# A change to a kernel

A Trainium2 kernel in raw Bass. Each change is traced through the code before it is run; then its result is given, and at the end why.

## The inputs

From the reference program:

~~~python
D_MODEL = 1024
BATCH = 1
SEQ = 256
DEPTH = 2
DEC_BATCH = 1
DEC_SEQ = 1024
PAST_LEN = 256
GRID_W = 64
N_EVEN = (DEPTH + 1) // 2
N_ODD = DEPTH // 2
A_WIDTH = D_MODEL // 2
A_GROUPS = 4
A_GROUP_DIM = A_WIDTH // A_GROUPS
CHUNK = 128
B_HEADS = 4
B_DK = (D_MODEL // 2) // B_HEADS
B_DV = (D_MODEL // 2) // B_HEADS
RET_CHUNK = 128
ROPE_BASE = 10000.0
ROPE_PAIRS_AXIS = B_DK // 4
POOL_WINDOWS = (2, 4, 8, 16)
POOL_GROUPS = len(POOL_WINDOWS)
POOL_DIM = D_MODEL // POOL_GROUPS
D_FF = 4 * D_MODEL
EPS = 1e-6
QK_W = B_HEADS * B_DK
V_W = B_HEADS * B_DV
IN_SPLITS = (A_WIDTH, 2 * A_WIDTH, 2 * A_WIDTH + QK_W, 2 * A_WIDTH + 2 * QK_W,
             2 * A_WIDTH + 2 * QK_W + V_W, 2 * A_WIDTH + 2 * QK_W + 2 * V_W)
IN_WIDTH = 2 * A_WIDTH + 2 * QK_W + 3 * V_W
OUT_WIDTH = A_WIDTH + V_W
kernel_name = "hybrid_gmlp_retention_pool_diffusion_step"
_drawn_inputs = setup_inputs
def setup_inputs(seed: int = 0) -> dict:
    key = jax.random.key(seed)
    ks = jax.random.split(key, 24)
    f32 = jnp.float32
    nrm = lambda k, shape, s: jax.random.normal(k, shape, f32) * s
    gammas = 1.0 - 2.0 ** (-5.0 - jnp.arange(B_HEADS, dtype=f32))
    decay_base = jnp.log(-jnp.log(gammas))
    return {
        "x_prompt": nrm(ks[0], (BATCH, SEQ, D_MODEL), 1.0),
        "x_sample": nrm(ks[1], (DEC_BATCH, DEC_SEQ, D_MODEL), 1.0),
        "state_ret": nrm(ks[2], (DEC_BATCH, N_EVEN, 2, B_HEADS, B_DK, B_DV), 0.5),
        "c": nrm(ks[3], (DEC_BATCH, D_MODEL), 1.0),
        "c_ctx": nrm(ks[4], (D_MODEL,), 1.0),
        "ada_w": nrm(ks[5], (DEPTH, D_MODEL, 6 * D_MODEL), 0.5 * D_MODEL ** -0.5),
        "ada_b": nrm(ks[6], (DEPTH, 6 * D_MODEL), 0.01),
        "norm_mix": 1.0 + nrm(ks[7], (DEPTH, D_MODEL), 0.05),
        "norm_mlp": 1.0 + nrm(ks[8], (DEPTH, D_MODEL), 0.05),
        "mlp_w1": nrm(ks[9], (DEPTH, D_MODEL, D_FF), D_MODEL ** -0.5),
        "mlp_w2": nrm(ks[10], (DEPTH, D_FF, D_MODEL), D_FF ** -0.5),
        "ev_w_in": nrm(ks[11], (N_EVEN, D_MODEL, IN_WIDTH), D_MODEL ** -0.5),
        "ev_w_s": nrm(ks[12], (N_EVEN, A_GROUPS, CHUNK, CHUNK), CHUNK ** -0.5),
        "ev_b_s": 1.0 + nrm(ks[13], (N_EVEN, A_GROUPS, CHUNK), 0.1),
        "ev_vnorm": 1.0 + nrm(ks[14], (N_EVEN, A_GROUPS, A_GROUP_DIM), 0.05),
        "ev_decay": decay_base[None, None, :] + nrm(ks[15], (N_EVEN, 2, B_HEADS), 0.1),
        "ev_w_out": nrm(ks[16], (N_EVEN, OUT_WIDTH, D_MODEL), OUT_WIDTH ** -0.5),
        "od_w_pool": nrm(ks[17], (N_ODD, POOL_GROUPS, POOL_DIM, POOL_DIM), POOL_DIM ** -0.5),
        "od_pool_scale": 1.0 + nrm(ks[18], (N_ODD, D_MODEL), 0.1),
        "final_norm": 1.0 + nrm(ks[19], (D_MODEL,), 0.05),
    }
def setup_inputs(seed=0):
    import zlib
    import numpy as np
    out = dict(_drawn_inputs(seed))
    spreads = {}
    factors = {'ev_b_s': 3.946,
     'ev_vnorm': 7.988,
     'state_ret': 2.749,
     'norm_mlp': 2.959,
     'od_pool_scale': 3.259}
    for name, (base, spread) in spreads.items():
        noise = np.random.default_rng([zlib.crc32(name.encode()), seed]).standard_normal(out[name].shape)
        drawn = base * np.exp(spread * noise) if base else spread * noise
        out[name] = __import__('jax').numpy.asarray(drawn.astype(out[name].dtype))
    for name, factor in factors.items():
        out[name] = (out[name] * factor).astype(out[name].dtype)
    return out
~~~

## The kernel

This version passes the check below. Parts that the changes do not touch are left out, as marked.

~~~python
import numpy as np
import concourse.bass as bass
from concourse import mybir
F32 = mybir.dt.float32
F32R = mybir.dt.float32r
ALU = mybir.AluOpType
ACT = mybir.ActivationFunctionType
P = 128
D = 1024
DT = D // P
SAMPLE, PROMPT = 1024, 256
T = SAMPLE + PROMPT
NT = T // P
NS = SAMPLE // P
HEADS = 4
HW = HEADS * P
F = 4096
UC = 256
NCH = F // UC
HT = UC // P
NMOD = 6 * DT
# ... lines 22 to 24 left out
PW = SAMPLE + PROMPT + 4 * PADW
TB = [(0, 512, 1), (512, 512, 1), (1024, 256, 0)]
# ... lines 27 to 34 stand in the diff
U_OUT = N_IN
N_OUT = D // UC
U_MLP = [U_OUT + N_OUT, U_OUT + N_OUT + 2 * NCH + 1]
# ... lines 38 to 45 stand in the diff
def add_numbers(order):
# ... lines 47 to 54 left out
ADDS = [add_numbers(o) for o in NORM_ORDER]
# ... lines 56 to 61 left out
def after(eng, sem, n):
    if isinstance(n, int) and n <= 0:
        return
    eng.wait_ge(sem, n)
def build(nc, ctx, x_prompt, x_sample, state_ret, c, c_ctx, ada_w, ada_b, norm_mix, norm_mlp, mlp_w1, mlp_w2,
          ev_w_in, ev_w_s, ev_b_s, ev_vnorm, ev_decay, ev_w_out, od_w_pool, od_pool_scale, final_norm,
          small_const, pos_const, rope_const, y_prompt, y_sample, new_state):
    KB = 1024
    base = (nc.sbuf_base + 31) // 32 * 32
    def at(name, kb, shape, dt=F32):
        return nc.alloc_sbuf_tensor_at(name, shape, dt, offset=base + int(kb * KB))
    A_H, A_L, A_X, A_M, A_E, A_R0, A_R1, A_ST, A_AD, A_C = 0, 40, 80, 120, 140, 160, 176, 192, 200, 204
    hH = at("hH", A_H, [P, DT, T], F32R)
    hL = at("hL", A_L, [P, DT, T], F32R)
    X = at("X", A_X, [P, DT, T])
    midH = at("midH", A_M, [P, HT, T], F32R)
    midL = at("midL", A_M + 10, [P, HT, T], F32R)
    ringH = [at(f"ringH{i}", a, [P, 2048], F32R) for i, a in enumerate((A_R0, A_R1))]
    ringL = [at(f"ringL{i}", a + 8, [P, 2048], F32R) for i, a in enumerate((A_R0, A_R1))]
    stage = at("stage", A_ST, [P, 2048])
# ... lines 82 to 86 left out
    ada0 = [at(f"ada0_{i}", a, [P, DT, UC]) for i, a in enumerate([A_L + 8 * j for j in range(5)]
                                                                   + [A_M, A_M + 8, A_R1])]
# ... lines 89 to 94 stand in the diff
    ga = [at(f"ga{i}", A_E + 4 + 2 * i, [P, 512]) for i in range(2)]
    gaH = [at(f"gaH{i}", A_E + 8 + 2 * i, [P, 512], F32R) for i in range(2)]
# ... lines 97 to 99 left out
    qk = at("qk", A_X, [P, 2 * HEADS, T])
    rope = at("rope", A_M, [P, 2, SAMPLE])
    swap = [at(f"swap{i}", A_M + 8 + 4 * i, [P, SAMPLE]) for i in range(2)]
# ... lines 103 to 111 left out
    off = [A_C]
    def small(name, shape):
        n = int(np.prod(shape[1:])) * 4
        t = at(name, off[0], shape)
        off[0] += ((n + 31) // 32 * 32) / KB
        return t
    csm = small("csm", [P, P + 2 + 64])
    ident = csm[:, 0:P]
# ... lines 120 to 122 left out
    sc2 = small("sc2", [P, DT, 2])
    mod = small("mod", [P, 2, NMOD, 2])
    gain = [small(f"gain{q}", [P, DT, 2]) for q in range(4)]
    gpool = small("gpool", [P, DT, 2])
    eps_t = small("eps_t", [P, 1])
    dec = small("dec", [P, 8])
# ... lines 129 to 153 stand in the diff
    g_dram = nc.dram_tensor("gate_spill", [4, P, NT, UC], F32, kind="Internal").ap()
# ... lines 155 to 162 left out
            x_prompt[0].rearrange("(n p) d -> p n d", p=P)]
# ... lines 164 to 175 stand in the diff
    in_mm, in_ev, ws_in, ws_mm, ws_ev = sem("in_mm"), sem("in_ev"), sem("ws_in"), sem("ws_mm"), sem("ws_ev")
    v_bn, v_stat, v_sd, v_rstd, v_norm = sem("v_bn"), sem("v_stat"), sem("v_sd"), sem("v_rstd"), sem("v_norm")
    sp_mm, t_ok, a_ok, a_hi, a_lo, a_spilled = (sem("sp_mm"), sem("t_ok"), sem("a_ok"), sem("a_hi"), sem("a_lo"),
                                                sem("a_spilled", 2))
    rope_in, swap_in, rot_s, rot_c, rot_ok, gate_out = (sem("rope_in"), sem("swap_in", 2), sem("rot_s"), sem("rot_c"),
                                                        sem("rot_ok"), sem("gate_out"))
    pos_in, tab_exp, tab_ok, state_in, zero_ok = sem("pos_in"), sem("tab_exp"), sem("tab_ok"), sem("state_in"), sem("zero_ok")
    s_out, s_back, a_pr, a_sum = sem("s_out", 2), sem("s_back", 2), sem("a_pr"), sem("a_sum")
    kt_mm, kx_ok, kv_mm, s_ok, new_out = sem("kt_mm"), sem("kx_ok"), sem("kv_mm"), sem("s_ok"), sem("new_out")
    sc_mm, pt_ok, qd_ok, y_mm, y_bn, y_stat = sem("sc_mm"), sem("pt_ok"), sem("qd_ok"), sem("y_mm"), sem("y_bn"), sem("y_stat")
# ... lines 186 to 196 left out
        t0, w, _ = TB[tb]
        return slice(t0, t0 + w)
    def pair_pass(out, w_hi_ap, w_lo_ap, m_hi_ap, m_lo_ap, first, last, weights_moving=False):
        if weights_moving:
            terms = ((m_hi_ap, w_hi_ap), (m_hi_ap, w_lo_ap), (m_lo_ap, w_hi_ap))
        else:
            terms = ((w_hi_ap, m_hi_ap), (w_hi_ap, m_lo_ap), (w_lo_ap, m_hi_ap))
        for n, (a, b) in enumerate(terms):
            mm = nc.tensor.matmul(out, a, b, start=first and n == 0, stop=last and n == 2)
        return mm
# ... lines 207 to 209 left out
        return (bank[6], bank[5], bank[4])[tb] if q in TURN else (bank[6], bank[0], bank[1])[tb]
# ... lines 211 to 214 left out
    def xn_done(tb, d):
        return ((xn_ok, xn_v)[d % 2], 4 * tb + d // 2 + 1)
    def xn_total(q):
# ... lines 218 to 224 stand in the diff
            return (out_mm, NTB * HT * (U - 2 - U_OUT + 1))
        if U == U_POOL:
# ... lines 227 to 232 left out
    def _(sp):
        def raw(U, view, split=DT):
            after(sp, w_lo, U)
            sp.dma_start(stage[:, :].rearrange("p (k n) -> p k n", k=split), view).then_inc(w_raw, 16)
        def raw_static(U):
            if U < U_OUT:
                raw(U, win_v[:, :, IN_UNITS[U][2]:IN_UNITS[U][2] + UC])
            elif U < U_MLP[0]:
                raw(U, wout_v[:, :, (U - U_OUT) * UC:(U - U_OUT + 1) * UC])
            elif U == U_POOL:
                raw(U, wpool_v)
            else:
                l = 1 if U > U_POOL else 0
                raw_mlp(l, (U - U_MLP[l]) // 2, (U - U_MLP[l]) % 2)
# ... lines 247 to 252 left out
        def ada_tile(n, l, col):
            after(sp, a_sum, n)
            sp.dma_start(ada_st[:, :, :], ada_v[l][:, :, bass.ds(col, P)]).then_inc(a_raw, 16)
        for tb in range(NTB):
            n0, n1 = TB[tb][0] // P, (TB[tb][0] + TB[tb][1]) // P
            sp.dma_start(xtok[:, n0:n1, :], x_in[tb]).then_inc(x_loaded[tb], 16)
        for i in range(8):
            sp.dma_start(ada0[i][:, :, :], ada_v[0][:, :, i * UC:(i + 1) * UC]).then_inc(ada0_in[i], 16)
        raw_static(0)
# ... lines 262 to 284 stand in the diff
                        sp.wait_ge(a_hi, i + 1)
# ... lines 286 to 288 left out
                if IN_UNITS[v][1] == 1:
                    sp.wait_ge(sp_mm, 2 * NTB * HT)
                    sp.dma_start(rope[:, :, :], rope_const).then_inc(rope_in, 16)
            if v == 8:
# ... lines 293 to 299 stand in the diff
                for d in range(2):
# ... lines 301 to 340 left out
        if 4 * 2 + 2 >= NT:
            sp.wait_ge(qd_ok, 16)
            sp.dma_start(X[:, :, cols(1)], x_dram[:, :, cols(1)]).then_inc(x_back, 16)
# ... lines 344 to 354 stand in the diff
            next1()
            ada_tile(n0 + 2, 1, col + 2 * P)
# ... lines 357 to 370 left out
    def _(act):
# ... lines 372 to 425 left out
        for i in range(GRP):
            square(0, i)
            if i == 2 * DT - 1:
# ... lines 429 to 436 stand in the diff
                if ui == 0 and g in (0, 4, 8):
                    apply_hi(0, g // 4)
                if ui == 10 and g == 1:
# ... lines 440 to 443 left out
                                                     scale=ned[:, 4 * (a % 2) + h:4 * (a % 2) + h + 1])
# ... lines 445 to 451 stand in the diff
                    elif kind == "val":
                        if half == 0 and g == 0:
# ... lines 454 to 461 left out
                else:
# ... lines 463 to 471 left out
                    else:
                        if kind == "q" and half == 0 and g == 0:
                            act.wait_ge(x_spilled, 16)
                        hd = (HEADS if kind == "k" else 0) + HT * half + f
                        ev = nc.scalar.activation(qk[:, hd, cols(tb)], src, ACT.Copy,
# ... lines 477 to 494 stand in the diff
                gates += 1
# ... lines 496 to 521 left out
        def mlp(l, ch, first=False, last=False):
# ... lines 523 to 591 left out
    def _(pool):
        def split_lo(U, slot=None):
            slot = U % 2 if slot is None else slot
            pool.wait_ge(w_hi, U + 1)
            nc.gpsimd.tensor_tensor(ringL[slot][:, :], stage[:, :], ringH[slot][:, :].bitcast(F32),
                                    ALU.subtract).then_inc(w_lo, 1)
        def add_square(q, i):
            t, d = NORM_ORDER[q][i]
            add = ADDS[q][(t, d)]
            if add is None:
                return
            pool.wait_ge(sq_ok, GRP * q + i + 1)
            after(pool, sum_add, ADDS_PER_NORM * q + add)
            nc.gpsimd.tensor_tensor(acc2[q % 2][:, cols(t)], acc2[q % 2][:, cols(t)], sq_b[add % 2][:, 0:TB[t][1]], ALU.add).then_inc(sum_add, 1)
# ... lines 606 to 612 left out
        def ada_product(n, pr):
            pool.wait_ge(a_raw, 16 * (n + 1))
            pool.wait_ge(silu_ok, 1)
            c0, c1 = (sc2[:, :, i].unsqueeze(2).to_broadcast([P, DT, P]) for i in range(2))
            nc.gpsimd.tensor_tensor(ada_pr[pr][:, :, :], ada_st[:, :, :], c0, ALU.mult).then_inc(a_pr, 1)
            nc.gpsimd.tensor_tensor(ada_st[:, :, :], ada_st[:, :, :], c1, ALU.mult).then_inc(a_pr, 1)
# ... lines 619 to 622 left out
        pool.wait_ge(xt_mm, GRP)
        for tb in range(NTB):
            pool.wait_ge(rstd_ok, tb + 1)
# ... lines 626 to 639 stand in the diff
                    pool.wait_ge(a_ok, i + 1)
                    after(pool, a_spilled[i % 2], 32 * (i // 2))
                    nc.gpsimd.tensor_copy(gaH[i % 2][:, 0:w], ga[i % 2][:, 0:w]).then_inc(a_hi, 1)
# ... lines 643 to 653 stand in the diff
                    nc.gpsimd.affine_select(out=tab[:, a, :, :], in_=tab[:, a, :, :], compare_op=ALU.is_ge, fill=0.0,
                                            base=0, pattern=[[0, HEADS], [sign, P]], channel_multiplier=-sign).then_inc(tab_ok, 1)
# ... lines 656 to 662 left out
        for k in range(NT + 2):
# ... lines 664 to 669 left out
            if n >= 0:
# ... lines 671 to 673 left out
                nc.gpsimd.tensor_tensor(y1, y1, gt[n % 2][:, 1, :, :].rearrange("p a n -> p (a n)"), ALU.mult).then_inc(gm_b, 1)
                pool.wait_ge(gm_b, n + 1)
# ... lines 676 to 684 stand in the diff
            if first:
                for tb in range(NTB):
                    apply_xn(2 * l + 1, tb)
            if first:
# ... lines 689 to 700 stand in the diff
        mlp(0, 0, first=True)
# ... lines 702 to 739 left out
    def _(dve):
        V = nc.vector
# ... lines 742 to 744 left out
        def gains(q, dst=None):
            l, m = q // 2, q % 2
            v0 = (32 if m else 16) + DT * l
# ... lines 748 to 755 stand in the diff
        def apply(q, tb):
# ... lines 757 to 759 left out
            for d in range(DT + 1):
# ... lines 761 to 771 left out
                if d > 0:
                    i = GRP * TURN[q] + DT * tb + d - 1
                    dve.wait_ge(h_hi, i + 1)
# ... lines 775 to 792 stand in the diff
        V.tensor_copy(vec[:, :], bank[5][:, 0:68]).then_inc(vec_ev, 1)
        dve.wait_ge(vec_mm, 2)
        V.tensor_copy(adab[:, :], bank[4][:, 0:2 * NMOD]).then_inc(vec_ev, 1)
        for i, (t, d) in enumerate(BY_BLOCK):
            dve.wait_ge(xt_mm, i + 1)
            V.tensor_copy(X[:, d, cols(t)], bank[i % 4][:, 0:TB[t][1]]).then_inc(xt_ev, 1)
        for tb in range(NTB):
            rstd(0, tb)
# ... lines 801 to 822 stand in the diff
                e = V.bn_stats(vst[:, 4 * n + g, :], vtok[:, n, g * P:(g + 1) * P])
# ... lines 824 to 831 left out
        for n in range(NT):
            for g in range(4):
                a, j = vtok[:, n, g * P:(g + 1) * P], 4 * n + g
                e = V.tensor_scalar(a, a, vmv[:, j, 0:1], vmv[:, j, 1:2], ALU.subtract, ALU.mult)
# ... lines 836 to 842 stand in the diff
                dve.wait_ge(sp_mm, i + 1)
                after(dve, a_lo, i - 1)
                chunks = dict(c=w // P)
                V.scalar_tensor_tensor(out=ga[i % 2][:, 0:w].rearrange("p (c i) -> p c i", **chunks),
                                       in0=bank[4 + i % 2][:, 0:w].rearrange("p (c i) -> p c i", **chunks),
                                       scalar=vec[:, 64 + g:65 + g],
# ... lines 849 to 869 stand in the diff
# ... lines 870 to 888 left out
        for k in range(NT + 3):
# ... lines 890 to 907 left out
            if 0 <= n < NT:
# ... lines 909 to 921 left out
                V.scalar_tensor_tensor(out=rnm[n % 2][:, :], in0=rmv[n % 2][:, :, 0], scalar=-1.0, in1=rmv[n % 2][:, :, 1],
                                       op0=ALU.mult, op1=ALU.mult).then_inc(y_nmr, 1)
        dve.wait_ge(x_back, 16 * NTB)
# ... lines 925 to 930 stand in the diff
                dve.wait_ge(mid_hi[l], n0 + g + 1)
# ... lines 932 to 938 left out
            for g in range(NTB * HT):
# ... lines 940 to 943 left out
                V.tensor_tensor(r, r, r, ALU.mult).then_inc(sqr_ok[l], 1)
                if g > 0:
# ... lines 946 to 955 stand in the diff
# ... lines 956 to 961 left out
# ... lines 962 to 969 stand in the diff
# ... lines 970 to 1005 left out
        for t, d in BY_BLOCK:
            V.scalar_tensor_tensor(out=yT[:, d, cols(t)], in0=X[:, d, cols(t)], scalar=vec[:, 48 + d:49 + d],
                                   in1=acc2[0][:, cols(t)], op0=ALU.mult, op1=ALU.mult).then_inc(yt_ok, 1)
        for n in range(NT):
            dve.wait_ge(yt_mm, 2 * n + 2)
# ... lines 1011 to 1024 stand in the diff
            pe.wait_ge(sum_add, ADDS_PER_NORM * q + need)
            nc.tensor.matmul(total_bank(q, tb)[:, 0:TB[tb][1]], ones[:, :], acc2[q % 2][:, cols(tb)], start=True, stop=True).then_inc(sum_mm, 1)
# ... lines 1027 to 1030 left out
        for tb in range(NTB):
            pe.wait_ge(x_loaded[tb], 16)
            n0 = TB[tb][0] // P
            for d in range(DT):
                i = DT * tb + d
                after(pe, xt_ev, i - 3)
# ... lines 1037 to 1051 stand in the diff
                n = RSTEPS[st][d]
# ... lines 1053 to 1058 left out
        def state_values(st):
            j = ADVANCE.index(st)
            for d in range(2):
# ... lines 1062 to 1066 left out
                for h in range(HEADS):
# ... lines 1068 to 1092 stand in the diff
                        ts = slice(g * P, (g + 1) * P)
# ... lines 1094 to 1101 left out
                if kind == "u":
# ... lines 1103 to 1110 left out
                    mm.then_inc(sp_mm, 1)
                if ui in R_UNITS and g % 2 == 1 and g // 2 < len(R_UNITS[ui]) and R_UNITS[ui][g // 2] in ADVANCE:
# ... lines 1113 to 1124 stand in the diff
                pe.wait_ge(ws_ev, 1)
        pe.wait_ge(in_ev, G)
# ... lines 1127 to 1154 left out
        G = 0
        for u in range(N_OUT):
# ... lines 1157 to 1159 left out
            for g in range(NTB * HT):
# ... lines 1161 to 1163 left out
                for k in order:
                    if G == 0 and k == 0:
                        pe.wait_ge(a_back, 32)
                    mm = pair_pass(bank[G % 4][:, 0:TB[tb][1]], wH[:, k, fs], wL[:, k, fs], hH[:, k, cols(tb)],
# ... lines 1168 to 1173 stand in the diff
            UA, n0 = U_MLP[l] + 2 * ch, NTB * HT * ch
# ... lines 1175 to 1186 left out
            for tb in range(1 if first else 0, NTB):
                if first:
                    pe.wait_ge(h_lo, GRP * (l + 1) + DT * (tb + 1))
                for f in range(HT):
                    g = HT * tb + f
                    after(pe, relu_ok[l], n0 + g - 1)
                    for k in range(DT):
# ... lines 1194 to 1204 stand in the diff
                for d in range(DT):
                    i = DT * tb + d
                    after(pe, m2_ev[l], GRP * ch + i - 3)
                    for k in range(HT):
# ... lines 1209 to 1217 stand in the diff
        with pe.Fori(1, NCH - 1) as ch:
# ... lines 1219 to 1221 left out
        wH, wL = (r[U_POOL % 2][:, :].rearrange("p (k n) -> p k n", k=DT) for r in (ringH, ringL))
        for i, (tb, d) in enumerate(BY_PAIR):
# ... lines 1224 to 1231 left out
        for tb in range(NTB):
# ... lines 1233 to 1251 left out
    small = np.ones((P, P + 2 + 64), np.float32)
# ... lines 1253 to 1268 left out
    rope = np.stack([np.concatenate([cos, cos]), np.concatenate([-sin, sin])], axis=1).astype(np.float32)
# ... lines 1270 to 1286 left out
~~~

## The check

Each version is built for the chip and then run in the instruction-level simulator with its race detector on. The run must end, and the outputs must be finite and agree with the reference within bounds. A version can fail by a data race, a semaphore race, a deadlock, NaN or inf, wrong values, a read of memory that it has not written, or a refusal by the build. The simulator fills memory that was never written with NaN and refuses most reads of bytes that still belong to an earlier tile.

## Change 1, to the kernel above

~~~diff
--- before.py
+++ after.py
@@ -27,8 +27,9 @@
 NTB = len(TB)
 GRP = NTB * DT
 GRID_W = 64
-IN_UNITS = ([("v", i, 512 + i * UC, True) for i in range(2)] + [("u", i, i * UC, False) for i in range(2)]
-            + [("q", i, 1024 + i * UC, False) for i in range(2)] + [("k", i, 1536 + i * UC, False) for i in range(2)]
+IN_UNITS = ([("v", i, 512 + i * UC, True) for i in range(2)] + [("q", 0, 1024, False)]
+            + [("u", i, i * UC, False) for i in range(2)] + [("q", 1, 1024 + UC, False)]
+            + [("k", i, 1536 + i * UC, False) for i in range(2)]
             + [("val", i, 2048 + i * UC, True) for i in range(2)] + [("gf", i, 2560 + i * UC, True) for i in range(2)]
             + [("gb", i, 3072 + i * UC, True) for i in range(2)])
 N_IN = len(IN_UNITS)
@@ -38,8 +39,13 @@
 U_POOL = U_MLP[1] - 1
 IN_GROUPS = [NT if tok else NTB * HT for _, _, _, tok in IN_UNITS]
 IN_CUM = [sum(IN_GROUPS[:i]) for i in range(N_IN + 1)]
-ADA_IN = NMOD - 2 * DT
-ADA_PER_CHUNK = NMOD // NCH
+ADA_BATCH = NMOD // NCH
+ADA_IN_UNITS = {0: 0, 3: 1, 4: 2, 5: 3, 6: 4, 7: 5, 8: 6, 9: 7}
+ADA_IN = ADA_BATCH * len(ADA_IN_UNITS)
+ADA_L0 = NMOD - 2 * DT
+ADA_OUT_TILES = [range(n, min(n + ADA_BATCH, ADA_L0)) for n in range(ADA_IN, ADA_L0, ADA_BATCH)]
+BATCHES_IN = len(ADA_IN_UNITS)
+BATCHES_L0 = BATCHES_IN + len(ADA_OUT_TILES)
 BY_BLOCK = [(t, d) for t in range(NTB) for d in range(DT)]
 BY_PAIR = [(t, HT * u + f) for u in range(DT // HT) for t in range(NTB) for f in range(HT)]
 NORM_ORDER = [BY_BLOCK, BY_PAIR, BY_BLOCK, BY_PAIR, BY_BLOCK]
@@ -89,6 +95,7 @@
     xnT = at("xnT", A_H, [P, DT, T])
     rows = at("rows", A_R1 + 8, [P, P])
     ada_rows = at("ada_rows", A_R1 + 8.5, [P, P])
+    mod_rows = at("mod_rows", A_E, [2, 2 * DT * P])
     vtok = at("vtok", A_M, [P, NT, 512])
     ug = [at(f"ug{i}", A_E + 2 * i, [P, 512]) for i in range(2)]
     ws_raw = at("ws_raw", A_E, [P, 4, P])
@@ -129,25 +136,29 @@
     ned = small("ned", [P, 8])
     kd = small("kd", [P, 8])
     cd = small("cd", [P, 8])
-    ada_sum = [small(f"ada_sum{i}", [P, 2, P]) for i in range(2)]
     vmv = small("vmv", [P, NT * 4, 2])
     vst = small("vst", [P, NT * 4, 6])
     rst = [small(f"rst{i}", [P, 8, 6]) for i in range(2)]
     rmv = [small(f"rmv{i}", [P, 8, 2]) for i in range(2)]
     rnm = [small(f"rnm{i}", [P, 8]) for i in range(2)]
     ones = small("ones", [P, P])
+    ones_r = at("ones_r", off[0], [P, 8], F32R)
+    off[0] += 32 / KB
     A_V = off[0]
     r_b = [at(f"relu{i}", A_V + 2 * i, [P, 512]) for i in range(3)]
     acc2 = [at("acc0", A_E + 15, [P, T]), at("acc1", A_V + 6, [P, T])]
     ada_pr = [at("ada_pr_in", A_V, [P, DT, P]), at("ada_pr_mlp", A_E, [P, DT, P])]
-    ada_sum_in = [at(f"ada_sum_in{i}", A_V + 8 + i, [P, 2, P]) for i in range(3)]
+    ada_sum = [at("ada_sum_in", A_V + 4, [P, ADA_BATCH, 2, P]), at("ada_sum_mlp", A_E + 8, [P, ADA_BATCH, 2, P])]
+    ada_sH = [at("ada_sh_in", A_V + 7, [P, ADA_BATCH, 2, P], F32R), at("ada_sh_mlp", A_E + 4, [P, ADA_BATCH, 2, P], F32R)]
+    ada_sL = [at("ada_sl_in", A_V + 10, [P, ADA_BATCH, 2, P], F32R), at("ada_sl_mlp", A_E + 8, [P, ADA_BATCH, 2, P], F32R)]
     kx = [at(f"kx{i}", A_V + 4 * i, [P, 2, HEADS, P]) for i in range(2)]
     gt = [at(f"gt{i}", A_V + 4 * i, [P, 2, 2, UC]) for i in range(2)]
     S = [[at("SF0", A_AD, [P, HEADS, P]), at("SF1", A_AD + 2, [P, HEADS, P])],
          [at("SB0", A_M + 18, [P, HEADS, P]), at("SB1", A_V + 8, [P, HEADS, P])]]
-    assert base + (A_V + 11) * KB <= nc.sbuf_usable_end, (base + (A_V + 11) * KB, nc.sbuf_usable_end)
+    assert base + (A_V + 13) * KB <= nc.sbuf_usable_end, (base + (A_V + 13) * KB, nc.sbuf_usable_end)
     bank = [nc.alloc_psum_tensor(f"bank{i}", [P, 512], F32) for i in range(8)]
     ADA_BANK, WS_BANK = bank[7], bank[6]
+    ADA_COL0 = 4 * DT
     x_dram = nc.dram_tensor("x_spill", [P, DT, T], F32, kind="Internal").ap()
     a_dram = nc.dram_tensor("a_spill", [2, P, HEADS, T], F32, kind="Internal").ap()
     s_dram = nc.dram_tensor("state_spill", [2, NT, P, HEADS * P], F32, kind="Internal").ap()
@@ -164,12 +175,12 @@
     y_out = [y_sample[0, n * P:(n + 1) * P, :] for n in range(NS)] + [y_prompt[0, n * P:(n + 1) * P, :] for n in range(2)]
     def sem(name, n=None):
         return nc.alloc_semaphore(name) if n is None else [nc.alloc_semaphore(f"{name}{i}") for i in range(n)]
-    const_in, x_loaded, ada0_in = sem("const_in"), sem("x_loaded", NTB), sem("ada0_in", 8)
+    const_in, ones_ok, x_loaded, ada0_in = sem("const_in"), sem("ones_ok"), sem("x_loaded", NTB), sem("ada0_in", 8)
     fill_ok, vec_mm, vec_ev, silu_ok = sem("fill_ok"), sem("vec_mm"), sem("vec_ev"), sem("silu_ok")
     dec_exp, dec_neg, dec_tab = sem("dec_exp"), sem("dec_neg"), sem("dec_tab")
     xt_mm, xt_ev, x_spilled, ada0_mm, mod_ok, gain_ok = (sem("xt_mm"), sem("xt_ev"), sem("x_spilled"), sem("ada0_mm"),
                                                          sem("mod_ok"), sem("gain_ok"))
-    xn_v, h_lo_p = sem("xn_v"), sem("h_lo_p")
+    xn_v, row_ok, row_mm, a_shi, a_slo = sem("xn_v"), sem("row_ok"), sem("row_mm"), sem("a_shi"), sem("a_slo")
     w_raw, w_hi, w_lo, a_raw, a_mm = sem("w_raw"), sem("w_hi"), sem("w_lo"), sem("a_raw"), sem("a_mm")
     sq_ok, sum_add, sum_mm, rms_ok, rstd_ok = sem("sq_ok"), sem("sum_add"), sem("sum_mm"), sem("rms_ok"), sem("rstd_ok")
     xn_ok, hs_ok, h_hi, h_lo = sem("xn_ok"), sem("hs_ok"), sem("h_hi"), sem("h_lo")
@@ -218,7 +229,7 @@
         return 0 if q == 0 else GRP // 2 + GRP * (TURN[q] - 1)
     def slot_free(U):
         if U < 2:
-            return (ada0_mm, 2 * DT)
+            return (ada0_mm, 8)
         if U <= U_OUT + 1:
             return (in_mm, IN_CUM[U - 1])
         if U <= U_MLP[0] + 1:
@@ -262,23 +273,27 @@
         raw_static(1)
         sp.wait_ge(xt_ev, GRP)
         sp.dma_start(x_dram, X[:, :, :]).then_inc(x_spilled, 16)
-        n_ada = 0
+        def ada_l0(n):
+            ada_tile(n, 0, (2 * DT + n) * P)
         for v in range(N_IN):
-            tiles = min(3, ADA_IN - n_ada)
-            weights_after = tiles if v == 0 else min(tiles, 1)
-            for j in range(tiles + 1):
-                if j == weights_after and v + 2 <= U_OUT:
-                    raw_static(v + 2)
-                if j < tiles:
-                    ada_tile(n_ada, 0, (2 * DT + n_ada) * P)
-                    n_ada += 1
+            is_u = IN_UNITS[v][0] == "u"
+            n_ada = ADA_BATCH * ADA_IN_UNITS.get(v, 0)
+            if v in ADA_IN_UNITS:
+                ada_l0(n_ada)
+            if v + 2 <= U_OUT:
+                raw_static(v + 2)
+            if v in ADA_IN_UNITS and not is_u:
+                ada_l0(n_ada + 1)
+                ada_l0(n_ada + 2)
             if v == 0:
                 sp.wait_ge(h_lo, GRP)
                 sp.dma_start(ws_raw[:, :, :], ev_w_s[0].rearrange("g i j -> i g j")).then_inc(ws_in, 16)
                 sp.dma_start(bias_b[:, :, :].rearrange("p g i -> p (g i)"),
                              ev_b_s.rearrange("o g i -> o (g i)").to_broadcast([P, 4 * P])).then_inc(ws_in, 16)
-            if IN_UNITS[v][0] == "u":
+            if is_u:
                 for tb in range(NTB):
+                    if tb > 0:
+                        ada_l0(n_ada + tb)
                     for f in range(HT):
                         i = (IN_UNITS[v][1] * NTB + tb) * HT + f
                         g, w = HT * IN_UNITS[v][1] + f, TB[tb][1]
@@ -293,7 +308,7 @@
                 sp.wait_ge(rot_ok, 2 * HEADS)
                 sp.dma_start(tab[:, :, :, :].rearrange("p a h i -> p (a h i)"), pos_const).then_inc(pos_in, 16)
             if v == 10:
-                sp.wait_ge(a_mm, ADA_IN)
+                sp.wait_ge(a_sum, ADA_IN)
                 for d in range(2):
                     sp.dma_start(S[d][0][:, :, :], state_ret[0, 0, d].rearrange("h d e -> d h e")).then_inc(state_in, 16)
             for st in R_UNITS.get(v, ()):
@@ -344,11 +359,17 @@
         sp.wait_ge(sc_mm, NT)
         sp.wait_ge(qd_ok, 2 * NT)
         sp.dma_start(X[:, :, cols(2)], x_dram[:, :, cols(2)]).then_inc(x_back, 16)
-        for U in range(U_OUT + 2, U_MLP[0] + 2):
-            raw_static(U)
+        sp.wait_ge(y_mm, 2 * NT)
+        for u in range(N_OUT):
+            tiles = ADA_OUT_TILES[u] if u < len(ADA_OUT_TILES) else []
+            for n in tiles[:1]:
+                ada_l0(n)
+            raw_static(U_OUT + 2 + u)
+            for n in tiles[1:]:
+                ada_l0(n)
         def mlp0_loads(ch, next0, next1):
-            n0 = ADA_IN + ADA_PER_CHUNK * ch
-            col = ADA_PER_CHUNK * P * ch
+            n0 = ADA_L0 + ADA_BATCH * ch
+            col = ADA_BATCH * P * ch
             ada_tile(n0, 1, col)
             next0()
             ada_tile(n0 + 1, 1, col + P)
@@ -429,8 +450,17 @@
                 rms(0, 0)
         rms(0, 1)
         rms(0, 2)
-        act.wait_ge(w_raw, 16)
-        nc.scalar.activation(ringH[0][:, :], stage[:, :], ACT.Copy).then_inc(w_hi, 1)
+        for b in range(4):
+            act.wait_ge(ada0_mm, 2 * (b + 1))
+            nc.scalar.activation(mod_rows[0:2, 512 * b:512 * (b + 1)], bank[b][0:2, :], ACT.Copy).then_inc(row_ok, 1)
+            if b == 1:
+                act.wait_ge(w_raw, 16)
+                nc.scalar.activation(ringH[0][:, :], stage[:, :], ACT.Copy).then_inc(w_hi, 1)
+        def swap_halves(hd):
+            after(act, rot_ok, hd - 1)
+            act.wait_ge(in_ev, IN_CUM[IN_UNITS.index(("qk"[hd // HEADS], hd % HEADS // HT, 1024 + P * (hd - hd % HT), False))] + HT + hd % HT + 1)
+            for a, b in ((0, P // 2), (P // 2, 0)):
+                act.dma_start(swap[hd % 2][a:a + P // 2, :], qk[b:b + P // 2, hd, 0:SAMPLE]).then_inc(swap_in[hd % 2], 16)
         G, gates = 0, 0
         for ui, (kind, half, _, tok) in enumerate(IN_UNITS):
             for g in range(IN_GROUPS[ui]):
@@ -445,7 +475,7 @@
                     e.then_inc(tab_exp, 1)
                 act.wait_ge(in_mm, G + 1)
                 if tok:
-                    src = bank[G % 4][:, 0:UC]
+                    src = bank[G if ui == 0 and g < 8 else G % 4][:, 0:UC]
                     lo, hi = half * UC, (half + 1) * UC
                     if kind == "v":
                         ev = nc.scalar.activation(vtok[:, g, lo:hi], src, ACT.Gelu_apprx_tanh)
@@ -477,18 +507,17 @@
                                                   scale=float(P) ** -0.5 if kind == "k" else 1.0)
                 ev.then_inc(in_ev, 1)
                 G += 1
-                if kind in "qk" and tb == 1:
-                    if hd == 0:
-                        act.wait_ge(sp_mm, 2 * NTB * HT)
-                    after(act, rot_ok, hd - 1)
-                    act.wait_ge(in_ev, G)
-                    for a, b in ((0, P // 2), (P // 2, 0)):
-                        act.dma_start(swap[hd % 2][a:a + P // 2, :], qk[b:b + P // 2, hd, 0:SAMPLE]).then_inc(swap_in[hd % 2], 16)
+                if kind in "qk" and tb == 1 and hd >= HT:
+                    swap_halves(hd)
+                if ui == 2 and g == 3:
+                    act.wait_ge(v_stat, NT)
+                    nc.scalar.activation(vmv[:, :, 1], vmv[:, :, 1], ACT.Sqrt, bias=eps_t[:, :]).then_inc(v_sd, 1)
                 if g == 0:
                     split_static(ui + 1)
-            if kind == "v" and half == 1:
-                act.wait_ge(v_stat, NT)
-                nc.scalar.activation(vmv[:, :, 1], vmv[:, :, 1], ACT.Sqrt, bias=eps_t[:, :]).then_inc(v_sd, 1)
+            if kind == "u" and half == 1:
+                act.wait_ge(sp_mm, 2 * NTB * HT)
+                swap_halves(0)
+                swap_halves(1)
             if kind in ("gf", "gb"):
                 act.wait_ge(in_ev, G)
                 act.dma_start(g_dram[gates], gate_st[:, :, :]).then_inc(gate_out, 16)
@@ -626,14 +655,16 @@
             for d in range(0, DT, 2):
                 nc.gpsimd.tensor_tensor(xnT[:, d, cols(tb)], X[:, d, cols(tb)], acc2[0][:, cols(tb)], ALU.mult).then_inc(xn_ok, 1)
         split_lo(0)
-        n_ada = 0
+        def rotate_cos(hd):
+            pool.wait_ge(rope_in, 16)
+            pool.wait_ge(swap_in[hd % 2], 32 * (hd // 2 + 1))
+            nc.gpsimd.tensor_tensor(qk[:, hd, 0:SAMPLE], qk[:, hd, 0:SAMPLE], rope[:, 0, :], ALU.mult).then_inc(rot_c, 1)
         for ui, (kind, half, _, tok) in enumerate(IN_UNITS):
-            split_lo(ui + 1) if ui > 0 else None
-            for _ in range(min(3, ADA_IN - n_ada)):
-                ada_product(n_ada, 0)
-                n_ada += 1
-            if ui == 0:
-                split_lo(1)
+            split_lo(ui + 1)
+            n_ada = ADA_BATCH * ADA_IN_UNITS.get(ui, 0)
+            if ui in ADA_IN_UNITS and kind != "u":
+                for j in range(ADA_BATCH):
+                    ada_product(n_ada + j, 0)
             if kind == "u":
                 for g in range(NTB * HT):
                     i, w = NTB * HT * half + g, TB[g // HT][1]
@@ -643,11 +674,12 @@
                     pool.wait_ge(a_hi, i + 1)
                     nc.gpsimd.tensor_tensor(gaL[i % 2][:, 0:w], ga[i % 2][:, 0:w], gaH[i % 2][:, 0:w].bitcast(F32),
                                             ALU.subtract).then_inc(a_lo, 1)
-            if kind in "qk":
-                for hd in ((HEADS if kind == "k" else 0) + HT * half + f for f in range(HT)):
-                    pool.wait_ge(rope_in, 16)
-                    pool.wait_ge(swap_in[hd % 2], 32 * (hd // 2 + 1))
-                    nc.gpsimd.tensor_tensor(qk[:, hd, 0:SAMPLE], qk[:, hd, 0:SAMPLE], rope[:, 0, :], ALU.mult).then_inc(rot_c, 1)
+                    if g % 2 == 1:
+                        ada_product(n_ada + g // 2, 0)
+            if kind in "qk" and ui > 2 or kind == "u" and half == 1:
+                h0 = 0 if kind == "u" else (HEADS if kind == "k" else 0) + HT * half
+                rotate_cos(h0)
+                rotate_cos(h0 + 1)
             if ui == 10:
                 pool.wait_ge(tab_exp, 1)
                 for a, sign in ((0, 1), (1, -1)):
@@ -676,9 +708,13 @@
                 pool.wait_ge(gm_f, n + 1)
                 nc.gpsimd.tensor_tensor(y0, y0, y1, ALU.add).then_inc(b_ok, 1)
         split_lo(U_OUT + 1)
+        pool.wait_ge(y_mm, 2 * NT)
         for u in range(N_OUT):
-            for i in range(NTB * HT * u, NTB * HT * (u + 1)):
-                add_square(1, i)
+            tiles = ADA_OUT_TILES[u] if u < len(ADA_OUT_TILES) else []
+            for i in range(NTB * HT):
+                add_square(1, NTB * HT * u + i)
+                if i % 2 == 1 and i // 2 < len(tiles):
+                    ada_product(tiles[i // 2], 1)
             if u < N_OUT - 1:
                 split_lo(U_OUT + 2 + u)
         def mlp(l, ch, first=False, last=False):
@@ -689,12 +725,12 @@
                 pool.wait_ge(h_lo, GRP * (l + 2))
             split_lo(U_MLP[l] + 2 * ch + 1, (U_MLP[l] + 1) % 2)
             if l == 0:
-                ada_product(ADA_IN + ADA_PER_CHUNK * ch, 1)
+                ada_product(ADA_L0 + ADA_BATCH * ch, 1)
             if not (l == 1 and last):
                 split_lo(U_MLP[l] + 2 * ch + 2, U_MLP[l] % 2)
             if l == 0:
-                ada_product(ADA_IN + ADA_PER_CHUNK * ch + 1, 1)
-                ada_product(ADA_IN + ADA_PER_CHUNK * ch + 2, 1)
+                ada_product(ADA_L0 + ADA_BATCH * ch + 1, 1)
+                ada_product(ADA_L0 + ADA_BATCH * ch + 2, 1)
             if last:
                 for i in range(GRP):
                     add_square(2 * l + 2, i)
@@ -748,8 +784,9 @@
             V.scalar_tensor_tensor(out=gain[q][:, :, :], in0=mod[:, l, 3 * DT * m + DT:3 * DT * m + 2 * DT, :], scalar=1.0,
                                    in1=vec[:, v0:v0 + DT].unsqueeze(2).to_broadcast([P, DT, 2]),
                                    op0=ALU.add, op1=ALU.mult).then_inc(gain_ok, 1)
-        def mods(l, j0, j1, col, nth):
-            V.tensor_tensor(mod[:, l, j0:j1, :], ADA_BANK[:, col:col + 2 * (j1 - j0)].rearrange("p (j c) -> p j c", c=2),
+        def mods(l, j0, j1, col, nth, copies=2):
+            V.tensor_tensor(mod[:, l, j0:j1, :],
+                            ADA_BANK[:, col:col + 2 * copies * (j1 - j0)].rearrange("p (j c r) -> p j c r", c=2, r=copies)[:, :, :, 0],
                             adab[:, NMOD * l + j0:NMOD * l + j1].unsqueeze(2).to_broadcast([P, j1 - j0, 2]),
                             ALU.add).then_inc(mod_ok, 1)
             dve.wait_ge(mod_ok, nth)
@@ -775,18 +812,31 @@
                     dve.wait_ge(hs_ok, i + 1)
                     V.tensor_tensor(hL[:, d - 1, cols(tb)], hs_b[i % 2][:, 0:w], hH[:, d - 1, cols(tb)].bitcast(F32),
                                     ALU.subtract).then_inc(h_lo, 1)
-        def ada_reduce(n, pr, dst, ring):
-            after(dve, a_mm, n + 1 - ring)
+        def ada_reduce(n, j, pr, batch):
+            if pr == 1 and j == 0:
+                after(dve, a_mm, batch)
+            elif j == 0:
+                after(dve, a_slo, batch)
             for i, src in enumerate((ada_pr[pr], ada_st)):
                 dve.wait_ge(a_pr, 2 * n + i + 1)
-                e = V.tensor_reduce(dst[:, i, :], src[:, :, :].rearrange("p k n -> p n k"), mybir.AxisListType.X, ALU.add)
+                e = V.tensor_reduce(ada_sum[pr][:, j, i, :], src[:, :, :].rearrange("p k n -> p n k"), mybir.AxisListType.X,
+                                    ALU.add)
             e.then_inc(a_sum, 1)
+        def ada_halves(n, pr, batch, tiles=ADA_BATCH):
+            dve.wait_ge(a_sum, n + 1)
+            after(dve, a_mm, batch)
+            V.tensor_copy(ada_sH[pr][:, 0:tiles, :, :], ada_sum[pr][:, 0:tiles, :, :]).then_inc(a_shi, 1)
+            dve.wait_ge(a_shi, batch + 1)
+            V.tensor_tensor(ada_sL[pr][:, 0:tiles, :, :], ada_sum[pr][:, 0:tiles, :, :], ada_sH[pr][:, 0:tiles, :, :].bitcast(F32),
+                            ALU.subtract).then_inc(a_slo, 1)
         def update(mm, n, ev, src, gate_ap, t, d, own):
             dve.wait_ge(mm, n)
             if own is not None:
                 after(dve, *own)
             V.scalar_tensor_tensor(out=X[:, d, cols(t)], in0=src[:, 0:TB[t][1]], scalar=gate_ap, in1=X[:, d, cols(t)],
                                    op0=ALU.mult, op1=ALU.add).then_inc(ev, 1)
+        dve.wait_ge(fill_ok, 2)
+        V.tensor_copy(ones_r[:, :], ones[:, 0:8]).then_inc(ones_ok, 1)
         dve.wait_ge(dec_exp, 1)
         V.tensor_scalar(ned[:, :], dec[:, :], -1.0, None, ALU.mult).then_inc(dec_neg, 1)
         dve.wait_ge(vec_mm, 1)
@@ -801,22 +851,20 @@
             dve.wait_ge(rstd_ok, tb + 1)
             for d in range(1, DT, 2):
                 V.tensor_tensor(xnT[:, d, cols(tb)], X[:, d, cols(tb)], acc2[0][:, cols(tb)], ALU.mult).then_inc(xn_v, 1)
-        dve.wait_ge(ada0_mm, 2 * DT)
+        dve.wait_ge(row_mm, 1)
         dve.wait_ge(vec_ev, 2)
-        mods(0, 0, 2 * DT, 0, 1)
+        mods(0, 0, 2 * DT, 0, 1, 1)
         gains(0)
         dve.wait_ge(gain_ok, 1)
         for tb in range(NTB):
             apply(0, tb)
-        n_ada = [0]
-        def ada_reduces():
-            for _ in range(min(3, ADA_IN - n_ada[0])):
-                ada_reduce(n_ada[0], 0, ada_sum_in[n_ada[0] % 3], 3)
-                n_ada[0] += 1
-        ada_reduces()
+        def ada_batch(b):
+            for j in range(ADA_BATCH):
+                ada_reduce(ADA_BATCH * b + j, j, 0, b)
+            ada_halves(ADA_BATCH * b + ADA_BATCH - 1, 0, b)
+        ada_batch(0)
         dve.wait_ge(ws_mm, 1)
         V.tensor_copy(wsT[:, :, :].rearrange("p g i -> p (g i)"), WS_BANK[:, :]).then_inc(ws_ev, 1)
-        ada_reduces()
         for n in range(NT):
             dve.wait_ge(in_ev, IN_CUM[1] + n + 1)
             for g in range(4):
@@ -836,7 +884,8 @@
             e.then_inc(v_norm, 1)
         dve.wait_ge(ws_in, 32)
         for half in range(HT):
-            ada_reduces()
+            ui = 3 + half
+            b = ADA_IN_UNITS[ui]
             for g6 in range(NTB * HT):
                 i, tb = NTB * HT * half + g6, g6 // HT
                 g, w = HT * half + g6 % HT, TB[tb][1]
@@ -849,21 +898,23 @@
                                        in1=bias_b[:, g, :].unsqueeze(1).to_broadcast([P, w // P, P]),
                                        op0=ALU.mult, op1=ALU.add).then_inc(t_ok, 1)
                 dve.wait_ge(t_ok, i + 1)
-                dve.wait_ge(in_ev, IN_CUM[2 + half] + g6 + 1)
+                dve.wait_ge(in_ev, IN_CUM[ui] + g6 + 1)
                 V.tensor_tensor(ga[i % 2][:, 0:w], ga[i % 2][:, 0:w], ug[i % 2][:, 0:w], ALU.mult).then_inc(a_ok, 1)
+                if g6 % 2 == 1:
+                    ada_reduce(ADA_BATCH * b + g6 // 2, g6 // 2, 0, b)
+            ada_halves(ADA_BATCH * b + ADA_BATCH - 1, 0, b)
         dve.wait_ge(rope_in, 16)
         for hd in range(2 * HEADS):
-            if hd % 2 == 0:
-                ada_reduces()
             dve.wait_ge(swap_in[hd % 2], 32 * (hd // 2 + 1))
             V.tensor_tensor(swap[hd % 2][:, :], swap[hd % 2][:, :], rope[:, 1, :], ALU.mult).then_inc(rot_s, 1)
             dve.wait_ge(rot_s, hd + 1)
             dve.wait_ge(rot_c, hd + 1)
             V.tensor_tensor(qk[:, hd, 0:SAMPLE], qk[:, hd, 0:SAMPLE], swap[hd % 2][:, :], ALU.add).then_inc(rot_ok, 1)
-        while n_ada[0] < ADA_IN:
-            ada_reduces()
-        dve.wait_ge(a_mm, ADA_IN)
-        mods(0, 2 * DT, NMOD, 4 * DT, 2)
+            if hd % 2 == 1:
+                ada_batch(3 + hd // 2)
+        ada_batch(BATCHES_IN - 1)
+        dve.wait_ge(a_mm, BATCHES_IN)
+        mods(0, 2 * DT, 5 * DT, ADA_COL0, 2)
         gains(1)
         dve.wait_ge(dec_tab, 3)
         dve.wait_ge(state_in, 32)
@@ -925,6 +976,13 @@
         dve.wait_ge(mod_ok, 2)
         for i, (t, d) in enumerate(BY_PAIR):
             update(out_mm, i + 1, out_ev, bank[i % 4], mod[:, 0, 2 * DT + d, TB[t][2]:TB[t][2] + 1], t, d, None)
+            u, j = i // (NTB * HT), i % (NTB * HT) // 2
+            if i % 2 == 1 and u < len(ADA_OUT_TILES) and j < len(ADA_OUT_TILES[u]):
+                ada_reduce(ADA_OUT_TILES[u][j], j, 1, BATCHES_IN + u)
+                if j == len(ADA_OUT_TILES[u]) - 1:
+                    ada_halves(ADA_OUT_TILES[u][j], 1, BATCHES_IN + u, j + 1)
+        dve.wait_ge(a_mm, BATCHES_L0)
+        mods(0, 5 * DT, NMOD, ADA_COL0 + 4 * 3 * DT, 3)
         def mlp(l, ch, first=False, last=False):
             n0 = NTB * HT * ch
             def hidden_lo(g):
@@ -946,10 +1004,12 @@
                     hidden_lo(g - 1)
             hidden_lo(NTB * HT - 1)
             if l == 0:
-                ada_reduce(ADA_IN + ADA_PER_CHUNK * ch, 1, ada_sum[0], 2)
+                ada_reduce(ADA_L0 + ADA_BATCH * ch, 0, 1, BATCHES_L0 + ch)
             for i, (t, d) in enumerate(BY_BLOCK):
                 if l == 0 and i in (DT, 2 * DT):
-                    ada_reduce(ADA_IN + ADA_PER_CHUNK * ch + i // DT, 1, ada_sum[i // DT % 2], 2)
+                    ada_reduce(ADA_L0 + ADA_BATCH * ch + i // DT, i // DT, 1, BATCHES_L0 + ch)
+                    if i == 2 * DT:
+                        ada_halves(ADA_L0 + ADA_BATCH * ch + ADA_BATCH - 1, 1, BATCHES_L0 + ch)
                 n = GRP * ch + i
                 update(m2_mm[l], n + 1, m2_ev[l], bank[2 + i % 4], mod[:, l, 5 * DT + d, TB[t][2]:TB[t][2] + 1], t, d,
                        (m2_ev[l], n + 1 - GRP))
@@ -962,8 +1022,8 @@
         with dve.Fori(1, NCH - 1) as ch:
             mlp(0, ch)
         mlp(0, NCH - 1, last=True)
-        dve.wait_ge(a_mm, ADA_IN + NMOD)
-        mods(1, 0, NMOD, 0, 3)
+        dve.wait_ge(a_mm, BATCHES_L0 + NCH)
+        mods(1, 0, NMOD, 0, 4)
         gains(2)
         V.tensor_tensor(gpool[:, :, :], mod[:, 1, 2 * DT:3 * DT, :], vec[:, 56:56 + DT].unsqueeze(2).to_broadcast([P, DT, 2]),
                         ALU.mult).then_inc(gain_ok, 1)
@@ -1011,14 +1071,13 @@
             V.tensor_copy(ytok[:, n, 512:1024], bank[(2 * n + 1) % 4][:, :]).then_inc(yt_evv, 1)
     @block.tensor
     def _(pe):
-        def ada_mult(wt, out_ap, count):
-            for k in range(DT):
-                mm = nc.tensor.matmul(out_ap, wt(k), sc2[:, k, :], start=(k == 0), stop=(k == DT - 1))
-            mm.then_inc(count, 1)
-        def ada_total(n, src, col):
-            pe.wait_ge(a_sum, n + 1)
-            for i in range(2):
-                mm = nc.tensor.matmul(ADA_BANK[:, col(i)], src[:, i, :], ones[:, 0:1], start=True, stop=True)
+        def ada_total(batch, tiles, pr, col):
+            pe.wait_ge(a_slo, batch + 1)
+            for j in range(tiles):
+                for i in range(2):
+                    out = ADA_BANK[:, col(4 * j + 2 * i)]
+                    nc.tensor.matmul(out, ada_sH[pr][:, j, i, :], ones_r[:, 0:2], start=True, stop=False)
+                    mm = nc.tensor.matmul(out, ada_sL[pr][:, j, i, :], ones_r[:, 0:2], start=False, stop=True)
             mm.then_inc(a_mm, 1)
         def total(q, tb):
             need = 1 + max(a for (t, d), a in ADDS[q].items() if t == tb and a is not None)
@@ -1037,15 +1096,20 @@
                 for n in range(TB[tb][1] // P):
                     mm = nc.tensor.transpose(bank[i % 4][:, n * P:(n + 1) * P], xtok[:, n0 + n, d * P:(d + 1) * P], ident)
                 mm.then_inc(xt_mm, 1)
-            if tb > 0:
-                total(0, tb - 1)
-        total(0, NTB - 1)
         pe.wait_ge(silu_ok, 1)
+        pe.wait_ge(xt_ev, GRP)
         for i in range(8):
             pe.wait_ge(ada0_in[i], 16)
-            for f in range(HT):
-                j = HT * i + f
-                ada_mult(lambda k: ada0[i][:, k, f * P:(f + 1) * P], ADA_BANK[:, 2 * j:2 * j + 2], ada0_mm)
+            for k in range(DT):
+                mm = nc.tensor.matmul(bank[i // 2][0:2, UC * (i % 2):UC * (i % 2 + 1)], sc2[:, k, :], ada0[i][:, k, :],
+                                      start=(k == 0), stop=(k == DT - 1))
+            mm.then_inc(ada0_mm, 1)
+            if i in (0, 3, 5):
+                total(0, (0, 3, 5).index(i))
+        for j in range(2 * DT):
+            after(pe, row_ok, j // 4 + 1)
+            mm = nc.tensor.transpose(ADA_BANK[:, 2 * j:2 * j + 2], mod_rows[0:2, j * P:(j + 1) * P], ident[0:2, 0:2])
+        mm.then_inc(row_mm, 1)
         def state_keys(st):
             j = ADVANCE.index(st)
             for d in range(2):
@@ -1068,25 +1132,26 @@
                     mm = nc.tensor.matmul(bank[6 + d][:, h * P:(h + 1) * P], kx[j % 2][:, d, h, :],
                                           val[:, n, h * P:(h + 1) * P], start=True, stop=True)
                 mm.then_inc(kv_mm, 1)
-        G, n_ada = 0, 0
+        G = 0
         pe.wait_ge(mod_ok, 1)
         for ui, (kind, half, _, tok) in enumerate(IN_UNITS):
             pe.wait_ge(w_lo, ui + 1)
             wH, wL = (r[ui % 2][:, :].rearrange("p (k n) -> p k n", k=DT) for r in (ringH, ringL))
             if ui == 0:
-                for k in range(DT):
-                    pe.wait_ge(h_lo, k + 1)
-                    for g in range(4):
-                        ts = slice(g * P, (g + 1) * P)
-                        mm = pair_pass(bank[g][:, 0:UC], wH[:, k, :], wL[:, k, :], hH[:, k, ts], hL[:, k, ts],
-                                       k == 0, k == DT - 1, weights_moving=True)
-                        if k == DT - 1:
-                            mm.then_inc(in_mm, 1)
-                G = 4
-            for g in range(4 if ui == 0 else 0, IN_GROUPS[ui]):
+                for tb in range(NTB):
+                    for k in range(DT):
+                        pe.wait_ge(h_lo, DT * tb + k + 1)
+                        for g in range(TB[tb][0] // P, (TB[tb][0] + TB[tb][1]) // P):
+                            if k == 0:
+                                after(pe, in_ev, g - 7)
+                            ts = slice(g * P, (g + 1) * P)
+                            mm = pair_pass(bank[g % 8][:, 0:UC], wH[:, k, :], wL[:, k, :], hH[:, k, ts], hL[:, k, ts],
+                                           k == 0, k == DT - 1, weights_moving=True)
+                            if k == DT - 1:
+                                mm.then_inc(in_mm, 1)
+                G = IN_GROUPS[0]
+            for g in range(0 if ui > 0 else G, IN_GROUPS[ui]):
                 tb = (0 if g < 4 else 1 if g < 8 else 2) if tok else g // HT
-                if ui == 0:
-                    pe.wait_ge(h_lo, DT * (tb + 1))
                 after(pe, in_ev, G - 3)
                 for k in range(DT):
                     if tok:
@@ -1113,12 +1178,13 @@
                     state_keys(R_UNITS[ui][g // 2])
                 if ui in R_UNITS and g % 2 == 0 and g > 0 and g // 2 - 1 < len(R_UNITS[ui]) and R_UNITS[ui][g // 2 - 1] in ADVANCE:
                     state_values(R_UNITS[ui][g // 2 - 1])
-            for _ in range(min(3, ADA_IN - n_ada)):
-                c0 = 4 * DT + 2 * n_ada
-                ada_total(n_ada, ada_sum_in[n_ada % 3], lambda i: slice(c0 + i, c0 + i + 1))
-                n_ada += 1
+            if ui - 1 in ADA_IN_UNITS:
+                b = ADA_IN_UNITS[ui - 1]
+                c0 = ADA_COL0 + 4 * ADA_BATCH * b
+                ada_total(b, ADA_BATCH, 0, lambda i: slice(c0 + i, c0 + i + 2))
             if ui == 0:
                 pe.wait_ge(ws_in, 32)
+                pe.wait_ge(in_ev, 8)
                 for g in range(4):
                     mm = nc.tensor.transpose(WS_BANK[:, g * P:(g + 1) * P], ws_raw[:, g, :], ident)
                 mm.then_inc(ws_mm, 1)
@@ -1168,6 +1234,9 @@
                                    hL[:, k, cols(tb)], k == order[0], k == order[-1])
                 mm.then_inc(out_mm, 1)
                 G += 1
+            if 0 < u <= len(ADA_OUT_TILES):
+                c1 = ADA_COL0 + 4 * ADA_OUT_TILES[u - 1][0]
+                ada_total(BATCHES_IN + u - 1, len(ADA_OUT_TILES[u - 1]), 1, lambda i: slice(c1 + i, c1 + i + 2))
         for tb in range(NTB):
             total(1, tb)
         def mlp(l, ch, first=False, last=False):
@@ -1194,11 +1263,6 @@
                         mm = pair_pass(bank[g % 2][:, 0:TB[tb][1]], aH[:, k, f * P:(f + 1) * P], aL[:, k, f * P:(f + 1) * P],
                                        hH[:, k, cols(tb)], hL[:, k, cols(tb)], k == 0, k == DT - 1)
                     mm.then_inc(m1_mm[l], 1)
-            def ada(j):
-                if l == 0:
-                    c0 = 2 * ADA_PER_CHUNK * ch + 2 * j
-                    ada_total(ADA_IN + ADA_PER_CHUNK * ch + j, ada_sum[j % 2],
-                              lambda i: slice(c0 + i, c0 + i + 1) if isinstance(ch, int) else bass.ds(c0 + i, 1))
             pe.wait_ge(w_lo, UA + 2)
             for tb in range(NTB):
                 pe.wait_ge(mid_lo[l], n0 + HT * (tb + 1))
@@ -1209,9 +1273,12 @@
                         mm = pair_pass(bank[2 + i % 4][:, 0:TB[tb][1]], bH[:, k, d * P:(d + 1) * P], bL[:, k, d * P:(d + 1) * P],
                                        midH[:, k, cols(tb)], midL[:, k, cols(tb)], k == 0, k == HT - 1)
                     mm.then_inc(m2_mm[l], 1)
-                ada(tb)
                 if last and tb > 0:
                     total(2 * l + 2, tb - 1)
+            if l == 0:
+                c2 = 4 * ADA_BATCH * ch
+                ada_total(BATCHES_L0 + ch, ADA_BATCH, 1,
+                          lambda i: slice(c2 + i, c2 + i + 2) if isinstance(ch, int) else bass.ds(c2 + i, 2))
             if last:
                 total(2 * l + 2, NTB - 1)
         mlp(0, 0, first=True)
~~~

### Trace

1. Hunks in order.
 - `IN_UNITS` becomes v,v,q0,u0,u1,q1,k,k,val,val,gf,gf,gb,gb.
 - Ada tiles form batches of 3: ADA_IN=24, ADA_L0=32, out tiles 24-26, 27-29, 30-31, BATCHES_IN=8, BATCHES_L0=11.
 - `mod_rows` goes to A_E; `ada_sum/sH/sL` and `ones_r` are new; there are new semaphores.
 - `slot_free` now waits ada0_mm 8.
 - SP order, ACT row copies, `swap_halves` and the Sqrt move.
 - Pool products and rotations move.
 - DVE gets `ada_reduce/ada_halves` and `mods` with copies.
 - PE gets the row-form ada0 product, an 8-bank unit 0 and the F32R `ada_total`.

2. Space. The small area drops two 1024-byte tiles and gains 32 bytes for `ones_r`; the tail goes from 11 to 13 KiB. Net: -2048+32+2048 = +32 bytes against the passing layout. Listed smalls total 4512 bytes. The total cannot be fully formed because lines 120-122 and the base are unseen. Growth of 32 bytes is small.

3. Prologue. `bank[i // 2][0:2, ...]` takes stationary `sc2[:, k, :]` [128,2] and moving [128,256]: 256 columns, half a bank. PE waits `xt_ev, GRP`, so banks 0-3 are evacuated. The second half's start clears bits over a finished half only; its data stays. ACT reads bank b after ada0_mm 2(b+1), when PE has moved to another bank. Totals go to banks 6, 5, 4. The vec copies from banks 5 and 4 precede the xt copies on DVE, so xt_ev covers them.

4. Does `mod_rows` (A_E, 8 KiB) meet live data? ACT writes it after `rms(0, 2)`, so the squares and their adds are finished. acc0 starts at A_E+15. `ws_raw` loads after h_lo GRP, which follows DVE's `wait_ge(row_mm, 1)`. The transposes wait row_ok j//4+1, and output column pair 2j, read with copies=1. This closes.

5. Unit 0 in eight banks. g=7 writes bank 7 columns 0-255. DVE's read of bank 7 closes at `pe.wait_ge(mod_ok, 1)`. g=8 waits in_ev 1 and g=9 waits in_ev 2. ACT uses bank[G] for g<8, then banks 0 and 1. Unit 1 starts with G=10 on bank 2, waiting in_ev 7; G=12 on bank 0 waits 9. The WS transposes into bank 6 wait in_ev 8, which also frees bank 7 before the first total.

6. `ones_r` is read by PE, yet nothing printed waits on `ones_ok`. PE waits `a_slo`, raised by a much later DVE instruction. The Trainium skill's PSUM page says the VectorE queue is strict FIFO and that an engine-attached update fires on completion; DVE also passed many waits in between. The passing code likewise signals only the last of several DVE writes (`e.then_inc(v_norm, 1)`). `fill_ok` 2 covering `ones` rests on an unseen line.

7. Columns. Tile n goes to 32+4n+2i, two wide. Batches 0-7 fill 32-127. `mods(0, 2*DT, 5*DT, 32)` reads 24*4=96 columns; the third mods starts at 32+96 and reads 32. Layer 1 uses 12*ch up to 191. The layout j,c,r matches `[..., 0]`. Each start/stop pair is adjacent, so the bank-wide clear harms no open group.

8. Units 3 and 4. SP: ada 3, raw(5), spills of tb 0, ada 4 after a_sum 4, and so on. Pool multiplies tile 3 after g=1; DVE reduces it after g6=1, having raised a_ok 2. Tile 4 needs only a_sum 4. halves(1) waits a_mm 1 (PE end of unit 1); halves(2) waits a_mm 2 (end of unit 4), whose a_slo 2 came at the end of half 0. No cycle.

9. Early q0. qk heads 0 and 1 are written over X in unit 2, after `x_spilled`. `swap_halves(0)` waits sp_mm 12, so vtok under `swap` is dead. Its tuple lookup gives columns 1024, 1280, 1536, 1792 for heads 0, 2, 4, 6, all present; the in_ev target is group 2+f plus one. In unit 5, swap 2 and 3 need rot_ok 1 and 2, before DVE's batch 3. Pool does products 9-11, then rotations 2 and 3; DVE asks for batch 3, then those. halves(3) waits a_mm 3, PE end of unit 5. Units 6 and 7 need rot_ok 3-6, raised before batches 4 and 5.

10. Sqrt at unit 2, g=3 waits v_stat NT. DVE needs v results of units 0 and 1 and ws_mm, all earlier. Spatial matmuls begin in unit 3.

11. Batch 7: the total is at PE end of unit 10, and DVE waits a_mm 8 before states. R_UNITS is unseen. The old code's tile 31 total also came at the end of unit 10 and DVE waited for it in the same place, so state work needing DVE was already later. The S load over ada_st now waits a_sum 24, which marks the last read of ada_st. kx and SB1 overlap sums and halves; printed order puts DVE state work after a_mm 8, while the kx writer is unseen.

12. Output projection, a tight spot: does DVE wait on PE in a circle? At i=7 DVE has out_ev 8 and `ada_reduce` waits a_mm 9, which PE raises after groups 6-11. Group 11 on bank 3 needs update 7, hence out_ev 8: met exactly. The total needs a_slo 9, raised at i=5. At i=13 DVE waits a_mm 10; group 17 needs out_ev 14, just met; a_slo 10 came at i=11. Weights for u=2 come from raw U_OUT+2, issued after ada 24 only, and Pool splits them after the u=0 loop. Batch 10 halves come at i=15 with two tiles, the total at end of u=3, then mods 3.

13. SP overwrites A_AD after y_mm 20, so PE's S reads are done. The final-state DMA wait lies in unseen lines. Pool's A_E product follows add_square(1,1), which needs projection output and so all y. `ada_sL[1]` shares bytes with `ada_sum[1]`; the subtraction is elementwise in place, and the next reduction waits a_mm. Square buffers' address is unseen.

14. MLP chunk: reduce j=0 waits a_mm 11+ch, the total at the end of chunk ch-1; that total waits halves at i=16 of its own chunk. Final wait 27 = 11+16. In bank 7, mods 3 precedes a_slo 12, so PE's first layer-1 write is ordered.

15. Forecast: no printed line shows a fault. The riskiest new access is the reduction over `ada_sum[1]`/`ada_sL[1]` in the projection, ordered by `after(dve, a_mm, batch)` with the out_ev slack exactly sufficient. Residual doubt is overlays at A_E and A_V whose users are left out. A pass is expected.

Verdict before the run: it passes the check (chance of passing: 77 in 100).

### Result

The version passed the check.

## Why change 1 passed

A near version read memory that it had not written, or went out of bounds:

~~~text
RuntimeError: Attempt to read data for sbuf tensor ada_sum_mlp_145 (id: 102) accessed memory that's potentially conflicting with
  - ada_sl_mlp_149 (line 78, 
~~~

From that version to this one:

~~~diff
--- before.py
+++ after.py
@@ -823,10 +823,10 @@
                                     ALU.add)
             e.then_inc(a_sum, 1)
-        def ada_halves(n, pr, batch):
+        def ada_halves(n, pr, batch, tiles=ADA_BATCH):
             dve.wait_ge(a_sum, n + 1)
             after(dve, a_mm, batch)
-            V.tensor_copy(ada_sH[pr][:, :, :, :], ada_sum[pr][:, :, :, :]).then_inc(a_shi, 1)
+            V.tensor_copy(ada_sH[pr][:, 0:tiles, :, :], ada_sum[pr][:, 0:tiles, :, :]).then_inc(a_shi, 1)
             dve.wait_ge(a_shi, batch + 1)
-            V.tensor_tensor(ada_sL[pr][:, :, :, :], ada_sum[pr][:, :, :, :], ada_sH[pr][:, :, :, :].bitcast(F32),
+            V.tensor_tensor(ada_sL[pr][:, 0:tiles, :, :], ada_sum[pr][:, 0:tiles, :, :], ada_sH[pr][:, 0:tiles, :, :].bitcast(F32),
                             ALU.subtract).then_inc(a_slo, 1)
         def update(mm, n, ev, src, gate_ap, t, d, own):
@@ -981,5 +981,5 @@
                 ada_reduce(ADA_OUT_TILES[u][j], j, 1, BATCHES_IN + u)
                 if j == len(ADA_OUT_TILES[u]) - 1:
-                    ada_halves(ADA_OUT_TILES[u][j], 1, BATCHES_IN + u)
+                    ada_halves(ADA_OUT_TILES[u][j], 1, BATCHES_IN + u, j + 1)
         dve.wait_ge(a_mm, BATCHES_L0)
         mods(0, 5 * DT, NMOD, ADA_COL0 + 4 * 3 * DT, 3)
~~~

The delicate place is the A_E overlay: `ada_sum_mlp` and `ada_sl_mlp` both start at `A_E + 8`, so each `ada_halves` turns the sum bytes into low-half bytes. A later batch must rewrite, under the sum name, every slot that it will read.

Out batches 8 and 9 have three tiles each, and batch 10 has only 30 and 31. Its two reductions write slots 0 and 1, while slot 2 was last written as `ada_sL[1]` by batch 9. The call at i=15 passes `j + 1`, which is 2, and the slices `0:tiles` keep both DVE instructions off slot 2. PE's `ada_total` takes two tiles as well.

The near version copied `ada_sum[pr][:, :, :, :]`. The message names a read of `ada_sum_mlp` against `ada_sl_mlp`; it is cut before the instruction, but the batch-10 full-width copy is the likely reader. The rule, from the check and message, is that the simulator refuses most reads of bytes last written under another tensor's name, this copy's among them. MLP batches rewrite all three slots before their halves. On a chip, not run, the near version's slot 2 result would be unused, because PE multiplies two tiles only.

The trace in hindsight. The forecast was right. Step 12 held the deciding fact, "Batch 10 halves come at i=15 with two tiles", and step 13 held the overlay, "`ada_sL[1]` shares bytes with `ada_sum[1]`". They were never joined: slot 2 was not asked about. Step 15 closed the overlay with `after(dve, a_mm, batch)`, which orders reuse but does not refresh slot 2; the `0:tiles` slices keep both DVE instructions off it. Steps 2, 6, 11, 13 and 15 leaned on left-out lines; the build settles the space total, and the pass settles, for the simulator only, the fill covered by `fill_ok`, the state overlays and the square buffers.

To carry over. When two named tensors share bytes and work goes in batches, check the short batch: each full-width read should cover only slots last written under the name being read, since the simulator refuses most other reads and a semaphore on reuse does not refresh the unwritten slot.
